# A change to a kernel

A Trainium2 kernel in raw Bass. Each change is traced through the code before it is run; then its result is given, and at the end why.

## The inputs

From the reference program:

~~~python
D_MODEL = 1024
BATCH = 1
SEQ = 256
DEPTH = 2
DEC_BATCH = 1
DEC_SEQ = 1024
PAST_LEN = 256
GRID_W = 64
HEAD_DIM = 64
A_HEADS = 8
A_KV_HEADS = 2
A_GROUP = A_HEADS // A_KV_HEADS
A_WIDTH = A_HEADS * HEAD_DIM
B_HEADS = 4
B_QK_DIM = 32
B_V_DIM = 64
B_WIDTH = B_HEADS * B_V_DIM
C_HEADS = 4
C_DK = 32
C_DV = 64
C_WIDTH = C_HEADS * C_DV
GATE_RANK = 16
GLA_TAU = 16.0
CHUNK = 64
D_MIX = A_WIDTH + B_WIDTH + C_WIDTH
Q_BLOCK = 128
ROPE_THETA = 10000.0
EPS = 1e-6
IN_SIZES = (A_WIDTH, A_KV_HEADS * HEAD_DIM, A_KV_HEADS * HEAD_DIM,
            B_HEADS * 2 * B_QK_DIM, B_HEADS * 2 * B_QK_DIM, B_WIDTH,
            C_HEADS * C_DK, C_HEADS * C_DK, C_WIDTH, 2 * GATE_RANK, D_MIX)
IN_WIDTH = sum(IN_SIZES)
kernel_name = 'hybrid_diffusion_parallel_heads_step'
~~~

The reference program's inputs, by name, type and shape:

~~~text
x_prompt: float32 [1, 256, 1024]
x_sample: float32 [1, 1024, 1024]
c: float32 [1, 1024]
cache_a_k: float32 [1, 2, 2, 256, 64]
cache_a_v: float32 [1, 2, 2, 256, 64]
cache_b_k: float32 [1, 2, 4, 256, 64]
cache_b_v: float32 [1, 2, 4, 256, 64]
state_c_fwd: float32 [1, 2, 4, 32, 64]
state_c_bwd: float32 [1, 2, 4, 32, 64]
c_ctx: float32 [1024]
w_mod: float32 [2, 1024, 3072]
b_mod: float32 [2, 3072]
g_pre: float32 [2, 1024]
g_post: float32 [2, 1024]
w_in: float32 [2, 1024, 3104]
w_out: float32 [2, 1024, 1024]
a_q_gain: float32 [2, 64]
a_k_gain: float32 [2, 64]
b_lambda_q1: float32 [2, 32]
b_lambda_k1: float32 [2, 32]
b_lambda_q2: float32 [2, 32]
b_lambda_k2: float32 [2, 32]
b_out_gain: float32 [2, 64]
c_gate_w_fwd: float32 [2, 16, 128]
c_gate_b_fwd: float32 [2, 128]
c_gate_w_bwd: float32 [2, 16, 128]
c_gate_b_bwd: float32 [2, 128]
c_out_gain: float32 [2, 64]
~~~

## The kernel

This version passes the check below. Parts that the changes do not touch are left out, as marked.

~~~python
from contextlib import ExitStack
import concourse.bass as bass
from concourse import mybir
F32 = mybir.dt.float32
F32R = mybir.dt.float32r
ACT = mybir.ActivationFunctionType
ALU = mybir.AluOpType
AX_X = mybir.AxisListType.X
P = 128
D_MODEL = 1024
DEPTH = 2
SEQ, DEC_SEQ, PAST = 256, 1024, 256
GRID_W = 64
HEAD_DIM = 64
A_HEADS, A_KV = 8, 2
B_HEADS, B_QK, B_V = 4, 32, 64
C_HEADS, C_DK, C_DV = 4, 32, 64
RANK, TAU = 16, 16.0
EPS = 1e-6
ROPE_THETA = 10000.0
KD = D_MODEL // P
TS = DEC_SEQ // P
TP = SEQ // P
T = TS + TP
TOK = T * P
NB = 512
Z_COLS = 3 * NB
# ... lines 28 to 30 left out
IN_WIDTH = U_COL0 + D_MODEL
BLOCKS = [("z", 2 * NB, NB), ("z", 0, NB), ("z", NB, NB), ("c", C_COL0, NB),
          ("u", U_COL0, NB), ("u", U_COL0 + NB, NB), ("lr", LR_COL0, P)]
Z_BLOCKS = 3
RING = 12
STAGES = 4
def tile_rows(t):
    return slice(t * P, (t + 1) * P)
class Chain:
    def __init__(self, eng, sem):
        self.eng, self.sem, self.n = eng, sem, 0
    def __call__(self, ins):
        self.n += 1
        ins.then_inc(self.sem, 1)
        self.eng.wait_ge(self.sem, self.n)
class ProjectionFront:
    def __init__(self, nc, ctx, l, io, per, s):
        self.l, self.io, self.per, self.s = l, io, per, s
        self.stage = ctx.enter_context(nc.sbuf_tensor("w_stage", [P, STAGES, NB], F32))
        self.xs = ctx.enter_context(nc.sbuf_tensor("x_tiles", [P, 2, D_MODEL], F32))
        self.xn = ctx.enter_context(nc.sbuf_tensor("x_normed", [P, D_MODEL], F32))
        self.ss = ctx.enter_context(nc.sbuf_tensor("x_stats", [P, 3, T], F32))
        self.tp = [ctx.enter_context(nc.psum_tensor(f"h_tr{i}", [P, KD, P], F32)) for i in range(2)]
    def load_x(self, sp, t):
        s, io = self.s, self.io
        if t >= 2:
            sp.wait_ge(s["p_xn"], t - 1)
        new, old, r = ((io["y_sample"], io["x_sample"], t * P) if t < TS
                       else (io["y_prompt"], io["x_prompt"], (t - TS) * P))
        with sp.If(self.l < 1):
            sp.dma_start(self.xs[:, t % 2, :], old[r:r + P, :]).then_inc(s[f"p_x{t % 2}"], 16)
        with sp.Else():
            sp.dma_start(self.xs[:, t % 2, :], new[r:r + P, :]).then_inc(s[f"p_x{t % 2}"], 16)
    def load_w(self, sp, first, end):
        s = self.s
        for n in range(first, min(end, KD * len(BLOCKS))):
            (_, c0, cols), k = BLOCKS[n // KD], n % KD
            if n >= STAGES:
                sp.wait_ge(s["p_wlo"], n - STAGES + 1)
            sp.dma_start(self.stage[:, n % STAGES, 0:cols],
                         self.io["w_in"][bass.ds(self.l, 1), k * P:(k + 1) * P, c0:c0 + cols].rearrange("a p n -> (a p) n")
                         ).then_inc(s[f"p_w{n % STAGES}"], 16)
    def square(self, act, t):
        s, ss = self.s, self.ss
        act.wait_ge(s[f"p_x{t % 2}"], 16 * (t // 2 + 1))
        if t:
            act.wait_ge(s["p_turned"], t)
        act.activation(self.xn[:, :], self.xs[:, t % 2, :], ACT.Square, accum_out=ss[:, 0, t:t + 1]).then_inc(s["p_sq"], 1)
        act.wait_ge(s["p_sq"], t + 1)
        act.activation(ss[:, 1, t:t + 1], ss[:, 0, t:t + 1], ACT.Sqrt, bias=self.per["eps"][:, :],
                       scale=1.0 / D_MODEL).then_inc(s["p_std"], 1)
    def norm_x(self, dve, t):
        s, ss = self.s, self.ss
        dve.wait_ge(s["p_std"], t + 1)
        dve.reciprocal(ss[:, 2, t:t + 1], ss[:, 1, t:t + 1]).then_inc(s["p_rstd"], 1)
        dve.wait_ge(s["p_rstd"], t + 1)
        dve.tensor_scalar(self.xn[:, :], self.xs[:, t % 2, :], ss[:, 2, t:t + 1], None, ALU.mult).then_inc(s["p_xn"], 1)
    def turn(self, pe, t):
        s = self.s
        pe.wait_ge(s["p_xn"], t + 1)
        if t >= 2:
            pe.wait_ge(s["p_h32"], t - 1)
        for k in range(KD):
            mm = pe.transpose(self.tp[t % 2][:, k, :], self.xn[:, k * P:(k + 1) * P], self.per["ident"][:, :])
        mm.then_inc(s["p_turned"], 1)
def modulation_block(nc, l, io, per, f, s):
    NT = 3 * KD
    PARTS = 3
    HEAD = 2 * D_MODEL
    with ExitStack() as ctx:
        def sb(name, shape, dt=F32):
            return ctx.enter_context(nc.sbuf_tensor(name, shape, dt))
# ... lines 103 to 112 left out
        acc = [ctx.enter_context(nc.psum_tensor(f"mod_acc{i}", [P, NB], F32)) for i in range(PARTS)]
        tr = ctx.enter_context(nc.psum_tensor("mod_tr", [P, NB], F32))
# ... lines 115 to 117 left out
        def layer(ap):
            return ap[bass.ds(l, 1)]
        @block.sync
        def _(sp):
            def load_w(k, c0, c1):
                sp.dma_start(w[:, k, c0:c1], io["w_mod"][bass.ds(l, 1), k * P:(k + 1) * P, c0:c1].rearrange("a p n -> (a p) n")
                             ).then_inc(s[f"m_w{k}" if c0 == 0 else f"m_g{k}"], 16)
            load_w(0, 0, HEAD)
            f.load_x(sp, 0)
            for k in range(1, KD):
                load_w(k, 0, HEAD)
            f.load_x(sp, 1)
            for k in range(KD):
                load_w(k, HEAD, 3 * D_MODEL)
            f.load_w(sp, 0, STAGES)
        @block.tensor
        def _(pe):
            def products(pair, first, end):
                for k in (2 * pair, 2 * pair + 1):
                    pe.wait_ge(s[f"m_w{k}" if first == 0 else f"m_g{k}"], 16)
                for a in range(first, end):
                    for c in range(2):
                        for r in range(2):
                            x = 32 * (2 * c + r)
                            n0 = (2 * a + c) * NB
                            mm = pe.matmul(acc[a][x:x + 32, :], cond[:, 2 * pair + r, :], w[:, 2 * pair + r, n0:n0 + NB],
                                           start=(pair == 0), stop=(pair == KD // 2 - 1), tile_position=(0, x))
                    if pair == KD // 2 - 1:
                        mm.then_inc(s["m_used"], 1)
            def turn(a):
                pe.wait_ge(s["m_evac"], a + 1)
                for m in range(NB // P):
                    mm = pe.matmul(cols[a][:, m, :, :].rearrange("p c g -> p (c g)"), parts[:, a, m * P:(m + 1) * P], per["sel"][:, :],
                                   start=True, stop=True)
                mm.then_inc(s["m_turned"], 1)
# ... lines 153 to 166 left out
        def _(act):
            C = C_HEADS * C_DK
# ... lines 169 to 193 left out
        def _(dve):
            do = Chain(dve, s["m_dve"])
            def both(ap, n):
                return ap.unsqueeze(1).broadcast_to([P, 2, n])
            def add_bias(out, a):
                for g in range(2):
                    do(dve.tensor_tensor(out[:, g, :].rearrange("p (c m) -> p c m", c=2), cols[a][:, :, :, g].rearrange("p m c -> p c m"),
                                         bcols[:, a * KD:(a + 1) * KD].rearrange("p (c m) -> p c m", c=2), ALU.add))
# ... lines 202 to 206 left out
            do(dve.tensor_tensor(prod[:, :, :], lams[:, 0:4:2, :], lams[:, 1:4:2, :], ALU.mult))
            dve.tensor_reduce(dots[:, :], prod[:, :, :], AX_X, ALU.add).then_inc(s["m_dot"], 2)
            dve.wait_ge(s["m_exp"], 1)
            do(dve.tensor_tensor(per["neg_lam"][:, :], dots[:, 1:2], dots[:, 0:1], ALU.subtract))
# ... lines 211 to 223 left out
def projection_block(nc, l, io, per, f, s):
    with ExitStack() as ctx:
        def sb(name, shape, dt=F32):
            return ctx.enter_context(nc.sbuf_tensor(name, shape, dt))
# ... lines 228 to 237 left out
        zp = [ctx.enter_context(nc.psum_tensor(f"z_acc{i}", [P, NB], F32)) for i in range(4)]
        block = ctx.enter_context(nc.Block())
        Zs, Us = io["Zs"], io["Us"]
        NW = KD * len(BLOCKS)
        def group(t):
            return 0 if t < TS else 1
# ... lines 244 to 255 left out
        U_BLOCK = [kind for kind, _, _ in BLOCKS].index("u")
        U_USE0 = first_use[U_BLOCK]
        def new_stores(slot, i):
            return sum(2 for j in range(slot, i, 3) if j % T >= TS and BLOCKS[j // T][1] > 0)
        def tok_block(tb):
            return slice(tb * NB, min((tb + 1) * NB, TOK))
        def free_ring(eng, n):
            b, k = divmod(n - RING, KD)
            if k < KD - 1:
                eng.wait_ge(s["p_wfree"], b * (KD - 1) + k + 1)
            else:
                eng.wait_ge(s["p_acc"], last_use[b] + 1)
# ... lines 268 to 282 left out
            def store_u(i):
                b, what, j = uses[i]
                q = Z_BLOCKS * T + i - U_USE0
                tb = tok_block(j)
                sp.wait_ge(s["p_ev"], i + 1)
                r0 = BLOCKS[b][1] - U_COL0 + int(what[1]) * P
                sp.dma_start(Us[r0:r0 + P, tb], zo[:, q % 3, 0:tb.stop - tb.start]).then_inc(s[f"p_out{q % 3}"], 16)
# ... lines 290 to 345 left out
            def hi_h(t):
                act.wait_ge(s["p_h32"], t + 1)
                act.copy(h_hi[:, :, tile_rows(t)], h32[:, :, :]).then_inc(s["p_hhi"], 1)
            def hi_w(n):
                cols = BLOCKS[n // KD][2]
                act.wait_ge(s[f"p_w{n % STAGES}"], 16 * (n // STAGES + 1))
                if n >= RING:
                    free_ring(act, n)
                act.copy(w_hi[:, n % RING, 0:cols], stage[:, n % STAGES, 0:cols]).then_inc(s["p_whi"], 1)
# ... lines 355 to 379 left out
            def head_std(i):
                if BLOCKS[i // T][1] > NB:
                    return
                heads = A_HEADS if BLOCKS[i // T][1] == 0 else A_KV
                n = i - T + 1
                act.wait_ge(s["p_hss"], n)
                act.activation(hst[:, i % 2, 1, 0:heads], hst[:, i % 2, 0, 0:heads], ACT.Sqrt, bias=per["eps"][:, :],
                               scale=1.0 / HEAD_DIM).then_inc(s["p_hstd"], 1)
# ... lines 388 to 410 left out
        def _(pool):
            for n in range(NW):
                cols = BLOCKS[n // KD][2]
                pool.wait_ge(s["p_whi"], n + 1)
                pool.tensor_tensor(w_lo[:, n % RING, 0:cols], stage[:, n % STAGES, 0:cols],
                                   w_hi[:, n % RING, 0:cols].bitcast(F32), ALU.subtract).then_inc(s["p_wlo"], 1)
        @block.vector
        def _(dve):
            do = Chain(dve, s["p_dve"])
            def affine(t):
                g = group(t)
                dve.wait_ge(s["p_turned"], t + 1)
                if t:
                    dve.wait_ge(s["p_h"], t)
                for k in range(KD):
                    ins = dve.tensor_scalar(h32[:, k, :], tp[t % 2][:, k, :], per["h_scale"][:, g, k:k + 1],
                                            per["h_shift"][:, g, k:k + 1], ALU.mult, ALU.add)
                ins.then_inc(s["p_h32"], 1)
            def lo_h(t):
                dve.wait_ge(s["p_hhi"], t + 1)
                dve.tensor_tensor(h_lo[:, :, tile_rows(t)], h32[:, :, :], h_hi[:, :, tile_rows(t)].bitcast(F32),
                                  ALU.subtract).then_inc(s["p_h"], 1)
            def heads_view(ap, heads):
                return ap.rearrange("p (h d) -> p h d", h=heads)
# ... lines 435 to 448 left out
            def head_sums(i):
                c0 = BLOCKS[i // T][1]
                if c0 > NB:
                    return
                heads = A_HEADS if c0 == 0 else A_KV
                dve.wait_ge(s["p_ev"], i + 1)
                w = heads * HEAD_DIM
                dve.tensor_reduce(hst[:, i % 2, 0, 0:heads], heads_view(tm[:, 0, 0:w], heads), AX_X,
                                  ALU.add).then_inc(s["p_hss"], 1)
            def finish_tile(i):
                b, t = divmod(i, T)
# ... lines 460 to 509 left out
CHUNK = 64
NC_S, NC_P = DEC_SEQ // CHUNK, SEQ // CHUNK
S_SLOTS = NC_S + 1 + NC_P + 1
def gla_block(nc, l, io, per, mid, att, s):
    CD, CV = C_HEADS * C_DK, C_HEADS * C_DV
    with ExitStack() as ctx:
        def sb(name, shape, dt=F32):
            return ctx.enter_context(nc.sbuf_tensor(name, shape, dt))
        def ps(name):
            return ctx.enter_context(nc.psum_tensor(name, [P, NB], F32))
# ... lines 520 to 537 left out
        oc = mid["oc"]
        def slot0(t):
            return 0 if t < TS else NC_S + 1
        def step_of(d, t, c):
            n = 2 * (t if t < TS else t - TS) + c
            chunks = NC_S if t < TS else NC_P
            return n if d == 0 else chunks - 1 - n
        backward = list(range(T - 1, TS - 1, -1)) + list(range(TS - 1, -1, -1))
        @block.sync
        def _(sp):
# ... lines 548 to 559 left out
            for d, name in enumerate(("new_state_c_fwd", "new_state_c_bwd")):
                for h in range(C_HEADS):
                    sp.dma_start(io[name][bass.ds(l, 1), h, :, :].rearrange("a x y -> (a x) y"),
                                 st[h * C_DK:(h + 1) * C_DK, d, S_SLOTS - 1, h * C_DV:(h + 1) * C_DV]).then_inc(s["g_new"], 16)
            sp.wait_ge(s["g_new"], 16 * 2 * C_HEADS)
        @block.tensor
        def _(pe):
# ... lines 567 to 575 left out
            def running_sums(t):
                if t == 2:
                    pe.wait_ge(s["g_gate"], 2)
                if t >= 2:
                    pe.wait_ge(s["g_exp"], t - 1)
                for d in range(2):
                    mm = pe.matmul(cum_ps[t % 2][:, d * P:(d + 1) * P], gate[:, t, d * CD:(d + 1) * CD], per["tri"][:, d, :],
                                   start=True, stop=True)
                mm.then_inc(s["g_cum"], 1)
# ... lines 585 to 634 left out
        def _(pool):
            def blockdiag(t):
                b = t % 2
                pool.wait_ge(s["g_qt"], t + 1)
                if t >= 2:
                    pool.wait_ge(s["g_at"], 2 * t - 2)
                for d in range(2):
                    ins = pool.tensor_tensor(qbd[:, b, d, :, :], qt[:, t, d, :].unsqueeze(1).broadcast_to([P, C_HEADS, P]),
                                             per["bdmask"][:, :].unsqueeze(2).broadcast_to([P, C_HEADS, P]), ALU.mult)
                ins.then_inc(s["g_qbd"], 1)
            pool.wait_ge(s["a_ones"], 4)
            split(pool, s, per, att, "A", 0, 0)
# ... lines 647 to 650 left out
        def _(act):
# ... lines 652 to 663 left out
            def exps(t):
# ... lines 665 to 674 left out
                for d in range(2):
                    for c in range(2):
                        cols = slice(c * CHUNK, (c + 1) * CHUNK)
                        ins = act.activation(ex[:, b, 2, d, cols], cum[:, d, cols], ACT.Exp, scale=-1.0 / TAU,
                                             bias=lc[:, b, d, c:c + 1])
                ins.then_inc(s["g_exp"], 1)
            exps(0)
            for t in range(T):
# ... lines 683 to 692 left out
        def _(dve):
# ... lines 694 to 709 left out
            def both(ap):
                return ap.unsqueeze(1).broadcast_to([P, 2, P])
            def scale_qk(t):
                b = t % 2
                dve.wait_ge(s["g_exp"], t + 1)
                if t >= 2:
                    dve.wait_ge(s["g_at"], 2 * t - 2)
                q, k = both(per["cqT"][:, tile_rows(t)]), both(per["ckT"][:, tile_rows(t)])
                dve.scalar_tensor_tensor(out=qt[:, t, :, :], in0=q, scalar=float(C_DK) ** -0.5, in1=ex[:, b, 0, :, :],
                                         op0=ALU.mult, op1=ALU.mult).then_inc(s["g_qt"], 1)
                dve.tensor_tensor(kt[:, b, 0, :, :], k, ex[:, b, 1, :, :], ALU.mult)
                dve.tensor_tensor(kt[:, b, 1, :, :], k, ex[:, b, 2, :, :], ALU.mult).then_inc(s["g_mul"], 1)
            def advance(d, t, c):
                n = slot0(t) + step_of(d, t, c)
                do(dve.scalar_tensor_tensor(out=st[:, d, n + 1, :], in0=st[:, d, n, :], scalar=el[:, t, d, c:c + 1],
                                            in1=st[:, d, n + 1, :], op0=ALU.mult, op1=ALU.add))
            scale_qk(0)
            for t in range(T):
                b = t % 2
                for d in range(2):
                    dve.wait_ge(s["g_at"], 2 * t + d + 1)
                    if t >= 2:
                        dve.wait_ge(s["g_o"], t - 1)
                    dve.tensor_tensor(am[:, b, d, :, :], at_ps[d][:, :].rearrange("p (h i) -> p h i", h=C_HEADS),
                                      per["tri"][:, d, :].unsqueeze(1).broadcast_to([P, C_HEADS, P]),
                                      ALU.mult).then_inc(s["g_am"], 1)
                if t + 1 < T:
                    scale_qk(t + 1)
                dve.wait_ge(s["g_ds"], t + 1)
                for c in range(2):
                    for d in range(2):
                        dst = st[:, d, slot0(t) + step_of(d, t, c) + 1, :].rearrange("p (h e) -> p h e", h=C_HEADS)
                        ins = dve.tensor_tensor(dst, ds_ps[c][:, d * CV:(d + 1) * CV].rearrange("p (h e) -> p h e", h=C_HEADS),
                                                per["bdmask"][:, :].unsqueeze(2).broadcast_to([P, C_HEADS, C_DV]), ALU.mult)
                ins.then_inc(s["g_dsm"], 1)
                dve.wait_ge(s["g_dsm"], t + 1)
                if t == 0:
                    dve.wait_ge(s["g_st0"], 16 * 2 * C_HEADS)
                for c in range(2):
                    advance(0, t, c)
            def join(n):
                t = backward[n]
                dve.wait_ge(s["g_inter"], n + 1)
                dve.tensor_tensor(oc[:, t, :], cum_ps[n % 2][:, 0:CV], oi[:, t, :], ALU.add).then_inc(s["g_oc"], 1)
            dve.wait_ge(s["g_oi"], T)
            for n, t in enumerate(backward):
                advance(1, t, 1)
                advance(1, t, 0)
                dve.sem_inc(s["g_bwd"], 1)
                if n == TP - 1:
                    dve.sem_inc(s["g_chain"], 1)
                if n >= 2:
                    join(n - 2)
            join(T - 2)
            join(T - 1)
KT = (PAST + DEC_SEQ + SEQ) // P
KT_S = (PAST + DEC_SEQ) // P
KEYS = KT * P
STEPS = KT_S + 1
PROMPT_AT = 5
TILE_AT = (0, 1, 2, 3, 4, None, 5, 6, 7, 8, 9)
GROUPS = ((0, 1), (2, 3), (4, 5), (6, 7), (8, 9))
LAST = 10
UNITS = 2 * A_HEADS
PREP = 30
PREP_Q, PREP_MAX, PREP_LAST = 3, 6, 27
NPB = 6
DIRECT = 1
SCORE_BANKS, WORK_BANKS = 3, 4
CHUNKS = 2 * KT_S + 1
PROMPT_USE = 20
SLOTS = (((0, 2), (2, 2), (4, 2)), ((6, 2), (8, 3), (11, 2)), ((13, 2), (15, 3), (18, 2)), ((20, 2), (22, 3), (25, 2)))
QK_W = {"A": HEAD_DIM, "B": B_QK}
SPLIT_CHAIN = {"A": 4, "B": 5}
def attention_front(nc, ctx):
    def sb(name, shape, dt=F32):
        return ctx.enter_context(nc.sbuf_tensor(name, shape, dt))
    return {
        "kraw": {u: sb(f"k_raw{u}", [P, KT, QK_W[u]]) for u in "AB"},
        "qraw": {u: sb(f"q_raw{u}", [P, T, QK_W[u]]) for u in "AB"},
        "v": {u: sb(f"v{u}", [P, KT, HEAD_DIM]) for u in "AB"},
        "kst": {u: sb(f"k_stack{u}", [P, KT, P], F32R) for u in "AB"},
        "qst": {u: sb(f"q_stack{u}", [P, T, P], F32R) for u in "AB"},
        "qst2": sb("q_stackA2", [P, T, P], F32R)}
def fresh(u, h):
    return u == "B" or h % (A_HEADS // A_KV) == 0
def raw_loads(u, h):
    return sum(48 if fresh(u, x) else 16 for x in range(h + 1))
def v_loads(u, h):
    return sum(32 for x in range(h + 1) if fresh(u, x))
def load_part(sp, s, l, io, u, dst, h, what, sem):
    w = HEAD_DIM if what == "v" else QK_W[u]
    if u == "A":
        kv = h // (A_HEADS // A_KV)
        c = {"q": h * HEAD_DIM, "k": A_HEADS * HEAD_DIM + kv * HEAD_DIM,
             "v": (A_HEADS + A_KV) * HEAD_DIM + kv * HEAD_DIM}[what]
    else:
        base, nb = (A_HEADS + 2 * A_KV) * HEAD_DIM, B_HEADS * 2 * B_QK
# ... lines 808 to 811 left out
    if what != "q":
        cache = io[f"cache_{u.lower()}_{what}"]
        head = h // (A_HEADS // A_KV) if u == "A" else h // 2
        c0 = (h % 2) * B_QK if (u == "B" and what == "k") else 0
        src = cache[bass.ds(l, 1), bass.ds(head, 1), :, bass.ds(c0, w)].rearrange("a b (t p) d -> p (a b t) d", p=P)
        sp.dma_start(dst[:, 0:first, 0:w], src).then_inc(s[sem], 16)
def load_qk(sp, s, l, io, att, u, h):
    if fresh(u, h):
        load_part(sp, s, l, io, u, att["kraw"][u], h, "k", f"a_raw{u}")
    load_part(sp, s, l, io, u, att["qraw"][u], h, "q", f"a_raw{u}")
def load_v(sp, s, l, io, att, u, h):
    if fresh(u, h):
        load_part(sp, s, l, io, u, att["v"][u], h, "v", f"a_v{u}")
def split(pool, s, per, att, u, h, chain0):
    n = [0]
    def do(ins):
        n[0] += 1
        ins.then_inc(s["a_pool"], 1)
        pool.wait_ge(s["a_pool"], chain0 + n[0])
    def copy(dst, src):
        one = per["one"][:, :].unsqueeze(2).broadcast_to(list(src.shape))
        return pool.tensor_tensor(dst, src, one, ALU.mult)
# ... lines 834 to 838 left out
    if u == "A":
        do(pool.tensor_tensor(ks[:, :, w:2 * w], k, ks[:, :, 0:w].bitcast(F32), ALU.subtract))
        do(copy(qs[:, :, w:2 * w], qs[:, :, 0:w].bitcast(F32)))
        ins = pool.tensor_tensor(att["qst2"][:, :, 0:w], q, qs[:, :, 0:w].bitcast(F32), ALU.subtract)
    else:
        do(pool.tensor_tensor(ks[:, :, 2 * w:3 * w], k, ks[:, :, 0:w].bitcast(F32), ALU.subtract))
        do(copy(ks[:, :, w:2 * w], ks[:, :, 0:w].bitcast(F32)))
        do(copy(qs[:, :, 2 * w:3 * w], qs[:, :, 0:w].bitcast(F32)))
        ins = pool.tensor_tensor(qs[:, :, w:2 * w], q, qs[:, :, 0:w].bitcast(F32), ALU.subtract)
    ins.then_inc(s[f"a_split{u}"], 1)
def split_lo(pool, s, att, u, h):
    w = QK_W[u]
    k, q, ks, qs = att["kraw"][u][:, :, :], att["qraw"][u][:, :, :], att["kst"][u], att["qst"][u]
    pool.wait_ge(s[f"a_hi{u}"], h)
    k_lo = ks[:, :, w:2 * w] if u == "A" else ks[:, :, 2 * w:3 * w]
    q_lo = att["qst2"][:, :, 0:w] if u == "A" else qs[:, :, w:2 * w]
    if fresh(u, h):
        pool.tensor_tensor(k_lo, k, ks[:, :, 0:w].bitcast(F32), ALU.subtract)
    pool.tensor_tensor(q_lo, q, qs[:, :, 0:w].bitcast(F32), ALU.subtract).then_inc(s[f"a_split{u}"], 1)
def attention_block(nc, l, io, per, mid, att, s):
    A, B = "A", "B"
    SCALE = {A: float(HEAD_DIM) ** -0.5, B: float(B_QK) ** -0.5}
    with ExitStack() as ctx:
        def sb(name, shape, dt=F32):
            return ctx.enter_context(nc.sbuf_tensor(name, shape, dt))
        v, kst, qst, qst2 = att["v"], att["kst"], att["qst"], att["qst2"]
        kT = {u: sb(f"kT{u}", [P, KEYS], F32R) for u in (A, B)}
        kT2 = sb("kTA2", [P, KEYS], F32R)
        qT = {u: sb(f"qT{u}", [P, TOK], F32R) for u in (A, B)}
        qT2 = {u: sb(f"qT2{u}", [P, TOK], F32R) for u in (A, B)}
        pr = sb("probs", [P, NPB, DEC_SEQ])
        acc = sb("prob_sums", [P, 2, DEC_SEQ])
        nmx = sb("neg_max_parts", [P, T, 3])
        rs = sb("recip_sums", [P, NB])
        rsp = sb("recip_prompt", [P, P])
        csq = sb("c_squares", [P, 2, C_HEADS * C_DV])
        stats = sb("c_stats", [P, 3, T, C_HEADS])
        sc = [ctx.enter_context(nc.psum_tensor(f"scores{i}", [P, NB], F32)) for i in range(SCORE_BANKS)]
        ob = ctx.enter_context(nc.psum_tensor("att_out", [P, NB], F32))
        wk = [ctx.enter_context(nc.psum_tensor(f"work{i}", [P, NB], F32)) for i in range(WORK_BANKS)]
        block = ctx.enter_context(nc.Block())
        m_cols = {A: qst2[:, :, HEAD_DIM], B: qst[B][:, :, 3 * B_QK]}
        def of_unit(p):
            return "AB"[p % 2], p // 2
        def summed(p):
            return KT_S - DIRECT
        def adds(p, i):
            before = sum(summed(x) - 1 for x in range(p))
            j = len([t for t in TILE_AT[:i + 1] if t is not None and t < summed(p)])
            return before + max(j - 1, 1)
        def chunk(p, i, c=0):
            return p * CHUNKS + 2 * i + c - (1 if i > PROMPT_AT else 0)
        def exps_done(p, i):
            return chunk(p, i, 0 if i == PROMPT_AT else 1) + 1
        def wanted(p, i):
            u, h = of_unit(p)
            return i >= PREP_Q or fresh(u, h)
        uses = [("prep", 0, i) for i in range(PREP) if wanted(0, i)]
        for p in range(UNITS):
            nxt = [("prep", p + 1, i) for i in range(PREP) if wanted(p + 1, i)] if p + 1 < UNITS else []
            at = len([x for x in nxt if x[2] < PROMPT_USE])
            uses += nxt[:at] + [("prompt", p, 0)] + nxt[at:] + [("sums", p, 0)]
        place = {x: n for n, x in enumerate(uses)}
        by_act = {n for n, (kind, p, i) in enumerate(uses) if kind == "prep" and (i < PREP_Q or i >= PREP_LAST)}
        act_count, work_count = [0], [0]
        for n, x in enumerate(uses):
            act_count.append(act_count[-1] + (n in by_act))
            work_count.append(work_count[-1] + (x[0] == "prep"))
        def prep_use(p, i):
            return place["prep", p, i]
        def prompt_use(p):
            return place["prompt", p, 0]
        def sums_use(p):
            return place["sums", p, 0]
        def worked(p, i):
            return work_count[prep_use(p, i) + 1]
        def wait_read(eng, x):
            if x in by_act:
                eng.wait_ge(s["a_wkact"], act_count[x + 1])
            else:
                eng.wait_ge(s["a_wkdve"], x + 1 - act_count[x + 1])
        def work_bank(eng, x):
            if x >= WORK_BANKS:
                wait_read(eng, x - WORK_BANKS)
            return wk[x % WORK_BANKS]
        def halves(t):
            return [(slice(c * HEAD_DIM, (c + 1) * HEAD_DIM), slice(c * t, (c + 1) * t)) for c in range(2)]
        @block.sync
        def _(sp):
            su, wst = output_front(per)
            for t in range(2):
                load_su(sp, s, io, su, t)
            for k in range(2):
                load_wo(sp, s, l, io, wst, k)
            for p in range(UNITS - 2):
                u, h = of_unit(p)
                sp.wait_ge(s[f"a_split{u}"], h + 1)
                load_qk(sp, s, l, io, att, u, h + 1)
                sp.wait_ge(s["a_pv"], (p + 1) * STEPS)
                load_v(sp, s, l, io, att, u, h + 1)
        @block.gpsimd
        def _(pool):
            for p in range(UNITS):
                u, h = of_unit(p)
                for j in range(1, summed(p)):
# ... lines 944 to 947 left out
                    if j == 1:
                        if p >= 2:
                            pool.wait_ge(s["a_sum"], p - 1)
                        ins = pool.tensor_tensor(a, pr[:, (n - 1) % NPB, :], pr[:, n % NPB, :], ALU.add)
                    else:
                        pool.wait_ge(s["a_add"], adds(p, i) - 1)
                        ins = pool.tensor_tensor(a, a, pr[:, n % NPB, :], ALU.add)
                    ins.then_inc(s["a_add"], 1)
                    if j == 6 and p + 2 < UNITS:
                        split_lo(pool, s, att, u, h + 1)
        @block.tensor
        def _(pe):
            def prep(p, i):
# ... lines 961 to 974 left out
                elif i < PREP_MAX or i >= PREP_LAST:
                    g = i - (PREP_Q if i < PREP_MAX else PREP_LAST)
                    src = qst2 if u == A and i >= PREP_LAST else qst[u]
                    for t in range(4 * g, min(4 * g + 4, T)):
                        mm = pe.matmul(bank[:, (t - 4 * g) * P:(t - 4 * g + 1) * P], src[:, t, :], per["ident_r"][:, :],
# ... lines 980 to 1012 left out
            def weigh(p, i):
# ... lines 1014 to 1017 left out
                if i == 0:
                    pe.wait_ge(s[f"a_v{u}"], v_loads(u, h))
                    pe.wait_ge(s["a_out"], p + 1)
                j = TILE_AT[i]
                if j is not None:
# ... lines 1023 to 1034 left out
            def sums(p):
                bank = work_bank(pe, sums_use(p))
                for j in range(summed(p), KT_S):
                    last = pr[:, (p * STEPS + TILE_AT.index(j)) % NPB, :]
                    for rows, q in halves(NB):
                        pe.matmul(bank[rows, :], per["ones"][:, :], last[:, q], start=(j == summed(p)), stop=False)
                pe.wait_ge(s["a_add"], adds(p, LAST))
                for rows, q in halves(NB):
                    mm = pe.matmul(bank[rows, :], per["ones"][:, :], acc[:, p % 2, q], start=False, stop=True)
                mm.then_inc(s["a_sum"], 1)
            def pieces(p, first, n):
                if p < UNITS:
                    for i in range(first, first + n):
                        if wanted(p, i):
                            prep(p, i)
            def ahead(p, i):
                for c in range(1 if i == PROMPT_AT else 2):
                    scores(p, i, c)
            def run_unit(p):
                nxt = p + 1
                for g in range(len(GROUPS) - 1):
                    for piece, step in zip(SLOTS[g], GROUPS[g + 1]):
                        pieces(nxt, *piece)
                        ahead(p, step)
                    pieces(nxt, *SLOTS[g][-1])
                    for i in GROUPS[g]:
                        weigh(p, i)
                ahead(p, LAST)
                for i in GROUPS[-1]:
                    weigh(p, i)
                pieces(nxt, PREP_LAST, PREP - PREP_LAST)
                weigh(p, LAST)
                sums(p)
                if nxt < UNITS:
                    for i in GROUPS[0]:
                        ahead(nxt, i)
            for i in range(PREP):
                prep(0, i)
            for i in GROUPS[0]:
                ahead(0, i)
            for p in range(UNITS):
                run_unit(p)
        @block.scalar
        def _(act):
            def stand(p, i):
# ... lines 1080 to 1082 left out
                if i < PREP_Q:
                    cols = slice(i * NB, (i + 1) * NB)
                    ins = act.copy(kT[u][:, cols], bank[:, :])
                    if u == A:
                        ins = act.copy(kT2[0:HEAD_DIM, cols], bank[0:HEAD_DIM, :])
                else:
                    g = i - PREP_LAST
                    cols = slice(g * NB, min((g + 1) * NB, TOK))
                    ins = act.copy(qT2[u][:, cols], bank[:, 0:cols.stop - cols.start])
                ins.then_inc(s["a_wkact"], 1)
            def exps(p, i):
                u, h = of_unit(p)
                n = p * STEPS + i
                if n >= NPB:
                    po, before = divmod(n - NPB, STEPS)
                    act.wait_ge(s["a_pv"], n - NPB + 1)
                    act.wait_ge(s["a_add"], adds(po, before))
                    j = TILE_AT[before]
                    if j is not None and j >= summed(po):
                        act.wait_ge(s["a_sum"], po + 1)
                for c in range(1 if i == PROMPT_AT else 2):
                    m = chunk(p, i, c)
                    act.wait_ge(s["a_scores"], m + 1)
                    act.activation(pr[:, n % NPB, c * NB:(c + 1) * NB], sc[m % SCORE_BANKS][:, :], ACT.Exp,
                                   scale=SCALE[u]).then_inc(s["a_exp"], 1)
            def split_hi(u, h):
# ... lines 1109 to 1120 left out
            def run_unit(p):
                u, h = of_unit(p)
                nxt = p + 1 if p + 1 < UNITS else None
                for i in range(STEPS):
                    exps(p, i)
# ... lines 1126 to 1130 left out
                        if i == LAST:
                            for x in range(PREP_LAST, PREP):
                                stand(nxt, x)
                    elif i == PROMPT_AT:
                        act.wait_ge(s["g_css"], 1)
                        act.activation(stats[:, 1, :, :], stats[:, 0, :, :], ACT.Sqrt, bias=per["eps"][:, :],
                                       scale=1.0 / C_DV).then_inc(s["g_cstd"], 1)
                    if i == PROMPT_AT and p + 2 < UNITS:
                        split_hi(u, h + 1)
            for i in range(PREP):
                if i < PREP_Q or i >= PREP_LAST:
                    stand(0, i)
            for p in range(UNITS):
                run_unit(p)
        @block.vector
        def _(dve):
            def maxima(p):
                u, h = of_unit(p)
                for i in range(PREP_Q, PREP_MAX):
                    cols = slice((i - PREP_Q) * NB, min((i - PREP_Q + 1) * NB, TOK))
                    dve.wait_ge(s["a_work"], worked(p, i))
                    dve.tensor_copy(qT[u][:, cols], wk[prep_use(p, i) % WORK_BANKS][:, 0:cols.stop - cols.start]
                                    ).then_inc(s["a_wkdve"], 1)
                for i in range(PREP_MAX, PREP_LAST):
                    if p and i == PROMPT_USE:
                        prompt_output(p - 1)
                    m = i - PREP_MAX
                    bank = wk[prep_use(p, i) % WORK_BANKS]
                    dve.wait_ge(s["a_work"], worked(p, i))
                    if m < 2 * TS:
                        dst, src = nmx[:, m // 2, m % 2:m % 2 + 1], bank[:, :]
                    else:
                        q0 = 2 * (m - 2 * TS)
                        dst = nmx[:, q0:q0 + 2, 2] if q0 < TS else m_cols[u][:, TS:T]
                        src = bank[:, :].rearrange("p (t n) -> p t n", t=2)
                    dve.tensor_reduce(dst, src, AX_X, ALU.max, negate=True).then_inc(s["a_wkdve"], 1)
                wait_read(dve, prep_use(p, PREP_LAST - 1))
                dve.tensor_reduce(m_cols[u][:, 0:TS], nmx[:, 0:TS, :], AX_X, ALU.min).then_inc(s["a_nm"], 1)
            def weighted(p, o, r, first, n):
                u, h = of_unit(p)
                for c, (rows, _) in enumerate(halves(n)):
                    cols = slice(first + c * n, first + (c + 1) * n)
                    if u == A:
                        d0 = (h % 2) * HEAD_DIM
                        ins = dve.tensor_tensor(mid["oa"][d0:d0 + HEAD_DIM, h // 2, cols], o[rows, 0:n], r[rows, 0:n], ALU.mult)
                    else:
                        bh, half = divmod(h, 2)
                        d0 = (bh % 2) * HEAD_DIM
                        dst = mid["ob"][d0:d0 + HEAD_DIM, half, bh // 2, cols]
                        if half:
                            ins = dve.scalar_tensor_tensor(out=dst, in0=o[rows, 0:n], scalar=per["neg_lam"][rows, 0:1],
                                                           in1=r[rows, 0:n], op0=ALU.mult, op1=ALU.mult)
                        else:
                            ins = dve.tensor_tensor(dst, o[rows, 0:n], r[rows, 0:n], ALU.mult)
                return ins
            def prompt_output(p):
                bank = wk[prompt_use(p) % WORK_BANKS]
                dve.wait_ge(s["a_pv"], p * STEPS + PROMPT_AT + 1)
                dve.reciprocal(rsp[:, :], bank[:, P:2 * P]).then_inc(s["a_rs"], 1)
                dve.wait_ge(s["a_rs"], p + 1)
                weighted(p, bank, rsp, DEC_SEQ, P).then_inc(s["a_wkdve"], 1)
            def output(p):
                dve.wait_ge(s["a_sum"], p + 1)
                dve.reciprocal(rs[:, :], wk[sums_use(p) % WORK_BANKS][:, :]).then_inc(s["a_wkdve"], 1)
                wait_read(dve, sums_use(p))
                weighted(p, ob, rs, 0, NB).then_inc(s["a_out"], 1)
            def gla_norm():
                do = Chain(dve, s["g_norm"])
                oc = mid["oc"]
                for t in range(0, T, 2):
                    do(dve.tensor_tensor(csq[:, :, :], oc[:, t:t + 2, :], oc[:, t:t + 2, :], ALU.mult))
                    ins = dve.tensor_reduce(stats[:, 0, t:t + 2, :], csq[:, :, :].rearrange("p t (h e) -> p t h e", h=C_HEADS), AX_X,
                                            ALU.add)
                    if t + 2 < T:
                        do(ins)
                ins.then_inc(s["g_css"], 1)
                dve.wait_ge(s["g_cstd"], 1)
                do(dve.reciprocal(stats[:, 2, :, :], stats[:, 1, :, :]))
                o4 = oc[:, :, :].rearrange("p t (h e) -> p (t h) e", h=C_HEADS)
                r3 = stats[:, 2, :, :].rearrange("p t h -> p (t h)").unsqueeze(2).broadcast_to([P, T * C_HEADS, C_DV])
                do(dve.tensor_tensor(o4, o4, r3, ALU.mult))
                do(dve.tensor_tensor(o4, o4, per["gains"][:, 3, :].unsqueeze(1).broadcast_to([P, T * C_HEADS, C_DV]), ALU.mult))
            dve.memset(kT2[HEAD_DIM:, :].bitcast(F32), 0.0).then_inc(s["a_out"], 1)
            dve.wait_ge(s["a_out"], 1)
            dve.memset(kT2[HEAD_DIM:HEAD_DIM + 2, :].bitcast(F32), 1.0)
            maxima(0)
            for p in range(UNITS - 1):
                maxima(p + 1)
                output(p)
            gla_norm()
            prompt_output(UNITS - 1)
            output(UNITS - 1)
def output_front(per):
    su = per["cv"][:, :, :].rearrange("p t c -> p (t c)")[:, 0:2 * D_MODEL].rearrange("p (b k t) -> p b k t", b=2, k=KD)
    return su, [per["cqT"], per["ckT"]]
def load_su(sp, s, io, su, t):
    sp.dma_start(su[:, t % 2, :, :], io["Us"][:, tile_rows(t)].rearrange("(k p) t -> p k t", p=P)).then_inc(s[f"o_su{t % 2}"], 16)
def load_wo(sp, s, l, io, wst, k):
    sp.dma_start(wst[k % 4][:, 0:D_MODEL], io["w_out"][bass.ds(l, 1), k * P:(k + 1) * P, :].rearrange("a p n -> (a p) n")
                 ).then_inc(s[f"o_w{k % 4}"], 16)
def output_block(nc, l, io, per, mid, s):
    KA, KB, KC = 4, 2, 2
    with ExitStack() as ctx:
        def sb(name, shape, dt=F32):
            return ctx.enter_context(nc.sbuf_tensor(name, shape, dt))
# ... lines 1236 to 1249 left out
        tp = [ctx.enter_context(nc.psum_tensor(f"c_tr{i}", [P, KC, P], F32)) for i in range(2)]
        bs = [ctx.enter_context(nc.psum_tensor(f"b_sums{i}", [P, KB, P], F32)) for i in range(2)]
        yp = [ctx.enter_context(nc.psum_tensor(f"y_acc{i}", [P, D_MODEL], F32)) for i in range(2)]
        block = ctx.enter_context(nc.Block())
        def group(t):
            return 0 if t < TS else 1
        BY_VECTOR = (2, 5)
        def wait_lo(eng, k):
            if k in BY_VECTOR:
                eng.wait_ge(s["o_wlo_dve"], BY_VECTOR.index(k) + 1)
            else:
                eng.wait_ge(s["o_wlo"], len([j for j in range(k + 1) if j not in BY_VECTOR]))
        def lo_part(eng, k):
            eng.wait_ge(s["o_whi"], k + 1)
            eng.tensor_tensor(w_lo[:, k, :], wst[k % 4][:, 0:D_MODEL], w_hi[:, k, :].bitcast(F32),
                              ALU.subtract).then_inc(s["o_wlo_dve" if k in BY_VECTOR else "o_wlo"], 1)
        @block.sync
        def _(sp):
            def next_su(t):
                sp.wait_ge(s["o_mix"], t - 1)
                load_su(sp, s, io, su, t)
            def load_x(t):
                if t >= 2:
                    sp.wait_ge(s["o_y"], t - 1)
                new, old, r = ((io["y_sample"], io["x_sample"], t * P) if t < TS
                               else (io["y_prompt"], io["x_prompt"], (t - TS) * P))
                with sp.If(l < 1):
                    sp.dma_start(xt[:, t % 2, :], old[r:r + P, :]).then_inc(s[f"o_x{t % 2}"], 16)
                with sp.Else():
                    sp.dma_start(xt[:, t % 2, :], new[r:r + P, :]).then_inc(s[f"o_x{t % 2}"], 16)
            def store(t):
                dst, r = (io["y_sample"], t * P) if t < TS else (io["y_prompt"], (t - TS) * P)
                sp.wait_ge(s["o_y"], t + 1)
                sp.dma_start(dst[r:r + P, :], yt[:, t % 2, :]).then_inc(s[f"o_st{t % 2}"], 16)
# ... lines 1284 to 1303 left out
        def _(pe):
            def turn(t):
                if t >= 2:
                    pe.wait_ge(s["o_mix"], t - 1)
                for k in range(KC):
                    mm = pe.transpose(tp[t % 2][:, k, :], mid["oc"][:, t, k * P:(k + 1) * P], per["ident"][:, :])
                mm.then_inc(s["o_turned"], 1)
                pe.wait_ge(s["o_bsq"], t + 1)
                if t >= 2:
                    pe.wait_ge(s["o_bstd"], t - 1)
                pe.matmul(bs[t % 2][:, :, :].rearrange("p k t -> p (k t)"), per["pair_ones"][:, :],
                          bsq[:, :, :].rearrange("p k t -> p (k t)"), start=True, stop=True).then_inc(s["o_bss"], 1)
# ... lines 1316 to 1335 left out
            def b_std(t):
                act.wait_ge(s["o_bss"], t + 1)
                if t >= 2:
                    act.wait_ge(s["o_bn"], t - 1)
                act.activation(bst[:, t % 2, :, :], bs[t % 2][:, :, :], ACT.Sqrt, bias=per["eps"][:, :],
                               scale=1.0 / B_V).then_inc(s["o_bstd"], 1)
            def hi(t):
                act.wait_ge(s["o_mix"], t + 1)
                if t >= 2:
                    act.wait_ge(s["o_acc"], t - 1)
                act.copy(m_hi[:, t % 2, :, :], mx[:, :, :]).then_inc(s["o_mhi"], 1)
            def w_split(k):
                act.wait_ge(s[f"o_w{k % 4}"], 16 * (k // 4 + 1))
                act.copy(w_hi[:, k, :], wst[k % 4][:, 0:D_MODEL]).then_inc(s["o_whi"], 1)
# ... lines 1350 to 1374 left out
        def _(pool):
            for k in range(KD):
                if k not in BY_VECTOR:
                    lo_part(pool, k)
        @block.vector
        def _(dve):
            do = Chain(dve, s["o_dve"])
            def b_diff(t):
                o = mid["ob"]
                if t:
                    dve.wait_ge(s["o_bss"], t)
                do(dve.tensor_tensor(bd[:, t % 2, :, :], o[:, 0, :, tile_rows(t)], o[:, 1, :, tile_rows(t)], ALU.add))
                dve.tensor_tensor(bsq[:, :, :], bd[:, t % 2, :, :], bd[:, t % 2, :, :], ALU.mult).then_inc(s["o_bsq"], 1)
# ... lines 1388 to 1401 left out
            def lo(t):
                dve.wait_ge(s["o_mhi"], t + 1)
                dve.tensor_tensor(m_lo[:, t % 2, :, :], mx[:, :, :], m_hi[:, t % 2, :, :].bitcast(F32),
                                  ALU.subtract).then_inc(s["o_mlo"], 1)
            def finish(t):
                b, g = t % 2, group(t)
                dve.wait_ge(s["o_std"], t + 1)
                do(dve.reciprocal(yst[:, 2, t:t + 1], yst[:, 1, t:t + 1]))
                dve.wait_ge(s["o_gp"], 16 * 2)
                dve.scalar_tensor_tensor(out=yt[:, b, :], in0=yp[b][:, :], scalar=yst[:, 2, t:t + 1], in1=gp[:, g, :],
                                         op0=ALU.mult, op1=ALU.mult).then_inc(s["o_y1"], 1)
                dve.wait_ge(s["o_y1"], t + 1)
                dve.wait_ge(s[f"o_x{b}"], 16 * (t // 2 + 1))
                dve.tensor_tensor(yt[:, b, :], yt[:, b, :], xt[:, b, :], ALU.add).then_inc(s["o_y"], 1)
            b_diff(0)
            b_diff(1)
# ... lines 1418 to 1431 left out
def prologue_block(nc, io, per, s):
    with ExitStack() as ctx:
        crow = ctx.enter_context(nc.sbuf_tensor("cond_rows", [2 * KD, P], F32))
        tr = ctx.enter_context(nc.psum_tensor("cond_tr", [P, NB], F32))
# ... lines 1436 to 1444 left out
        def _(sp):
            for dst, src in loads:
                sp.dma_start(dst, src).then_inc(s["c_load"], 16)
        @block.vector
        def _(dve):
# ... lines 1450 to 1458 left out
            dve.tensor_tensor(per["sel"][:, :].rearrange("p (c g) -> p c g", c=2), eye[:, :, 0, 0:2], eye[:, :, 1, 0:2],
                              ALU.add).then_inc(s["c_set"], 1)
            dve.wait_ge(s["c_set"], 8)
            for r in range(2):
# ... lines 1463 to 1465 left out
        def _(pe):
            pe.wait_ge(s["c_load"], 16 * len(loads))
            pe.transpose(tr[:, 0:2 * KD], crow[:, :], per["ident"][0:2 * KD, 0:2 * KD]).then_inc(s["c_tr"], 1)
        @block.scalar
        def _(act):
            act.wait_ge(s["c_tr"], 1)
            act.activation(per["cond"][:, :, :].rearrange("p k g -> p g k"), tr[:, 0:2 * KD].rearrange("p (g k) -> p g k", g=2),
                           ACT.Silu).then_inc(s["c_silu"], 1)
            act.wait_ge(s["c_silu"], 1)
SEMS = (["c_load", "c_set", "c_tr", "c_silu"]
# ... lines 1476 to 1485 left out
def program(nc, io):
    with ExitStack() as ctx:
        def sb(name, shape, dt=F32):
            return ctx.enter_context(nc.sbuf_tensor(name, shape, dt))
        s = {n: ctx.enter_context(nc.semaphore(n)) for n in SEMS}
        per = {
            "ident": sb("ident", [P, P]), "ident_r": sb("ident_r", [P, P], F32R), "tri": sb("tri", [P, 2, P]), "bdmask": sb("bdmask", [P, C_HEADS]),
            "cosA": sb("cosA", [P, TS, HEAD_DIM]), "sinA": sb("sinA", [P, TS, HEAD_DIM]),
            "cosB": sb("cosB", [P, TS, B_QK]), "sinB": sb("sinB", [P, TS, B_QK]),
            "ones": sb("ones", [P, HEAD_DIM]), "pair_ones": sb("pair_ones", [P, P]), "b_gain": sb("b_gain", [P, 1]),
            "cond": sb("cond", [P, KD, 2]), "sel": sb("sel", [P, 4]), "eps": sb("eps", [P, 1]), "one": sb("one", [P, 1]),
            "gains": sb("gains", [P, 4, HEAD_DIM]), "neg_lam": sb("neg_lam", [P, 1]),
            "h_scale": sb("h_scale", [P, 2, KD]), "h_shift": sb("h_shift", [P, 2, KD]), "post": sb("post", [P, 2, KD]),
            "gate_w": sb("gate_w", [2 * RANK + 1, 2 * C_HEADS * C_DK]), "lrT": sb("lrT", [2 * RANK + 1, TOK]),
            "cqT": sb("cqT", [P, TOK]), "ckT": sb("ckT", [P, TOK]), "cv": sb("cv", [P, T, C_HEADS * C_DV]),
        }
        io["Zs"] = nc.dram_tensor("z_scratch", [TOK, Z_COLS], F32).ap()
        io["Us"] = nc.dram_tensor("u_scratch", [D_MODEL, TOK], F32).ap()
        io["Gs"] = nc.dram_tensor("post_scratch", [2, D_MODEL], F32).ap()
        prologue_block(nc, io, per, s)
        with nc.Fori(0, DEPTH) as l:
            with ExitStack() as start:
                f = ProjectionFront(nc, start, l, io, per, s)
                modulation_block(nc, l, io, per, f, s)
                projection_block(nc, l, io, per, f, s)
            with ExitStack() as branch:
                mid = {n: branch.enter_context(nc.sbuf_tensor(n, shape, F32)) for n, shape in (
                    ("oa", [P, A_HEADS * HEAD_DIM // P, TOK]), ("ob", [P, 2, B_HEADS * B_V // P, TOK]), ("oc", [P, T, C_HEADS * C_DV]))}
                with ExitStack() as front:
                    att = attention_front(nc, front)
                    gla_block(nc, l, io, per, mid, att, s)
                    attention_block(nc, l, io, per, mid, att, s)
                output_block(nc, l, io, per, mid, s)
            nc.all_engine_barrier(sems_to_clear=range(s[SEMS[4]].num, s[SEMS[-1]].num + 1))
_OUTS = {"y_prompt": (1, SEQ, D_MODEL), "y_sample": (1, DEC_SEQ, D_MODEL),
# ... lines 1521 to 1531 left out
    def rope(d):
        half = d // 4
        freq = (f(ROPE_THETA) ** (-np.arange(half, dtype=f) / f(half))).astype(f)
        cos, sin = [], []
        for pos in (t // GRID_W, t % GRID_W):
            ang = pos.astype(f)[:, None] * freq[None, :]
            cos += [np.cos(ang), np.cos(ang)]
            sin += [-np.sin(ang), np.sin(ang)]
        return np.stack([np.concatenate(cos, 1), np.concatenate(sin, 1)]).astype(f)
# ... lines 1541 to 1543 left out
def kernel(**inputs):
# ... lines 1545 to 1549 left out
    for name, a in {**inputs, **shape_constants()}.items():
        a = np.ascontiguousarray(a)
        arrays[f"in_{name}"] = a
        io[name] = nc.dram_tensor(f"in_{name}", a.shape, mybir.dt.from_np(a.dtype), kind="ExternalInput").ap()
    for name, shape in _OUTS.items():
        io[name] = nc.dram_tensor(f"out_{name}", shape, F32, kind="ExternalOutput").ap()
# ... lines 1556 to 1564 left out
~~~

## The check

Each version is built for the chip and then run in the instruction-level simulator with its race detector on. The run must end, and the outputs must be finite and agree with the reference within bounds. A version can fail by a data race, a semaphore race, a deadlock, NaN or inf, wrong values, a read of memory that it has not written, or a refusal by the build. The simulator fills memory that was never written with NaN and refuses most reads of bytes that still belong to an earlier tile.

## Change 1, to the kernel above

~~~diff
--- before.py
+++ after.py
@@ -768,17 +768,17 @@
 STEPS = KT_S + 1
 PROMPT_AT = 5
 TILE_AT = (0, 1, 2, 3, 4, None, 5, 6, 7, 8, 9)
-GROUPS = ((0, 1), (2, 3), (4, 5), (6, 7), (8, 9))
+GROUPS = ((0, 1), (2, 3, 4), (5, 6, 7), (8, 9))
 LAST = 10
 UNITS = 2 * A_HEADS
 PREP = 30
 PREP_Q, PREP_MAX, PREP_LAST = 3, 6, 27
-NPB = 6
+NPB = 8
 DIRECT = 1
 SCORE_BANKS, WORK_BANKS = 3, 4
 CHUNKS = 2 * KT_S + 1
-PROMPT_USE = 20
-SLOTS = (((0, 2), (2, 2), (4, 2)), ((6, 2), (8, 3), (11, 2)), ((13, 2), (15, 3), (18, 2)), ((20, 2), (22, 3), (25, 2)))
+PROMPT_USE = 27
+SLOTS = (((0, 2), (2, 2), (4, 2), (6, 2)), ((8, 2), (10, 2), (12, 2), (14, 3)), ((17, 3), (20, 3), (23, 4)))
 QK_W = {"A": HEAD_DIM, "B": B_QK}
 SPLIT_CHAIN = {"A": 4, "B": 5}
 def attention_front(nc, ctx):
@@ -870,8 +870,7 @@
         acc = sb("prob_sums", [P, 2, DEC_SEQ])
         nmx = sb("neg_max_parts", [P, T, 3])
         rs = sb("recip_sums", [P, NB])
-        rsp = sb("recip_prompt", [P, P])
-        csq = sb("c_squares", [P, 2, C_HEADS * C_DV])
+        rsp, csq = rs[:, 0:P], rs[:, :].rearrange("p (t c) -> p t c", t=2)
         stats = sb("c_stats", [P, 3, T, C_HEADS])
         sc = [ctx.enter_context(nc.psum_tensor(f"scores{i}", [P, NB], F32)) for i in range(SCORE_BANKS)]
         ob = ctx.enter_context(nc.psum_tensor("att_out", [P, NB], F32))
@@ -1152,8 +1151,6 @@
                     dve.tensor_copy(qT[u][:, cols], wk[prep_use(p, i) % WORK_BANKS][:, 0:cols.stop - cols.start]
                                     ).then_inc(s["a_wkdve"], 1)
                 for i in range(PREP_MAX, PREP_LAST):
-                    if p and i == PROMPT_USE:
-                        prompt_output(p - 1)
                     m = i - PREP_MAX
                     bank = wk[prep_use(p, i) % WORK_BANKS]
                     dve.wait_ge(s["a_work"], worked(p, i))
@@ -1166,6 +1163,8 @@
                     dve.tensor_reduce(dst, src, AX_X, ALU.max, negate=True).then_inc(s["a_wkdve"], 1)
                 wait_read(dve, prep_use(p, PREP_LAST - 1))
                 dve.tensor_reduce(m_cols[u][:, 0:TS], nmx[:, 0:TS, :], AX_X, ALU.min).then_inc(s["a_nm"], 1)
+                if p:
+                    prompt_output(p - 1)
             def weighted(p, o, r, first, n):
                 u, h = of_unit(p)
                 for c, (rows, _) in enumerate(halves(n)):
~~~

### Trace

1. The hunks, in order.
   - `GROUPS` becomes (0,1),(2,3,4),(5,6,7),(8,9). `NPB` goes from 6 to 8, so `probs` has 8 slots of 4096 bytes. `PROMPT_USE` becomes 27 and `SLOTS` is redrawn with three rows.
   - `rsp` and `csq` become views of `rs`: `rs[:, 0:P]` and the whole of `rs` as [P, 2, 256].
   - The call `prompt_output(p - 1)` leaves the loop over preps 6..26.
   - That call returns at the end of `maxima`, after the `a_nm` increment.

2. Does each prep run exactly once, in the order of `uses`?
   - `run_unit` takes g = 0, 1, 2. Row 0 gives 0..7 around steps 2,3,4. Row 1 gives 8,9 / 10,11 / 12,13 / 14..16 around steps 5,6,7. Row 2 gives 17..19 / 20..22 / 23..26 around steps 8,9.
   - Then come `ahead(p, LAST)`, weigh 8,9, preps 27..29, weigh 10 and `sums`. Each row has one more piece than its group has steps, so `zip` drops only the trailing piece, which is issued separately.
   - Step 5 is weighed in g = 2, after prep 26 and before 27. `uses` with `PROMPT_USE = 27` gives 0..26, prompt, 27..29, sums. The orders agree.

3. Does the Vector queue read the banks in that same order? `wait_read` counts `a_wkdve` as `x + 1 - act_count[x + 1]`. The Vector engine reads preps 3..26 of p+1, then the prompt of p, then its sums bank. `wait_read(dve, prep_use(p, 26))` comes before the prompt read, and its count matches exactly the reads issued by then. No value is off by one.

4. Can the four work banks deadlock?
   - Prep 27 needs the bank of 24, 28 that of 25, and 29 that of 26; all are Vector reads before `prompt_output`.
   - `sums(p)` needs the prompt bank, since prompt,27,28,29,sums are five consecutive uses. `prompt_output(p)` waits for `a_pv` at p*11+6, which weigh 5 supplies before `sums`.
   - Preps 0..7 of p+1 now precede weigh 0 of unit p. The Vector engine reads 3..7 after `output(p-1)`, which needs `a_sum` p, already issued. Weigh 0 needs `a_out` p+1 from that same `output`. No cycle appears.
   - The exact positions of `stand` for preps 0..2 are left out. The new order has issued scores through step 4 before prep 6, where the old had issued step 3.

5. Can the `probs` ring block or be overwritten?
   - `exps` at n waits for `a_pv` n-7 and for the addition. Step 8 of a unit reuses step 0's slot, and weigh 0 is issued before scores 8.
   - Scores of step 7 are issued before weigh 2. Their three score banks need exps of steps 5 and 6, whose slots were step 8 or 9 of the previous unit, already weighed.
   - Step 10's slot is reused at step 7 of the next unit, with `a_sum` po+1. `sums(po)` precedes that unit's scores 2 onward. Of its unit's exps, Pool's tile 0 and 1 addition needs only 0 and 1.
   - Tile 9 sits in slot (11p+10) % 8 and `sums` indexes it with the same `NPB`.

6. Does the larger buffer fit? Bytes per partition.
   - `per`: 26672 up to and including `ckT`, plus 10240 for `cv`, is 36912. `mid` is 20480+20480+10240 = 51200. The front is 8448+6144+12288+10240+5120 = 42240.
   - The attention block: 12288+6144+10240+10240+32768+8192+120+2048+480 = 82520.
   - The total is 212872. The Trainium skill's SBUF page gives about 208 KiB usable, that is 212992, so 120 bytes remain.
   - Padding of the tiny tensors could consume that: rounding to 32 bytes would add 152. No printed line shows such rounding, so this remains a risk and not a finding. Unmerged, the scratch would have added 2560 and passed the limit.

7. Are the views legal? `rsp` is an AP, and both `rsp[:, :]` and `r[rows, 0:n]` with n = 128 stay inside it. `csq` is 2×256 = 512 fp32, exactly `rs`. The later rearrange "p t (h e)" splits a contiguous 256. Every view is written before it is read, by `reciprocal` or by the square.

8. Is the shared `rs` ordered in the ordinary units?
   - `prompt_output(p)` overwrites `rs[:, 0:128]` after `output(p-1)` read it. It waits for `a_pv` of step 5, behind weigh 0, which waits for the `a_out` of `output(p-1)`. Ordered.
   - `output(p)` overwrites all of `rs` after `weighted` read `rsp`. It waits for `a_sum` p+1, and `sums(p)` waited for the prompt bank's `a_wkdve`, which comes from that `weighted`. Ordered.

9. And at the tail?
   - After `output(14)` the first `csq` square follows the two `weighted` reads of `rs` with no wait. This is write-after-read on one engine.
   - The final `csq` reduction raises `g_css`, Scalar answers with `g_cstd`, and only then does `prompt_output(15)` write.
   - For `output(15)`, `sums(15)` has sums(14) and prompt 15 just before it, so its bank is that of prep 28 and `a_sum` does not cover the prompt read. This too is write-after-read on the Vector queue alone.
   - The PSUM page calls this queue strict FIFO, and the Vector page describes a drain before the next op. Its measured hazard is a read after a write seeing stale data, and it warns that an op which is not held starts earlier. Here the earlier op streams its reads ahead of the later op's writes at the same addresses. The reads of new values are all waited for: `a_rs`, `wait_read`, and `do` on the squares.

10. Do the late prompt read and the larger groups alter the other operands? `neg_lam`, `oa` and `ob` keep their writers. `kT`, `qT` and the maxima column of p+1 belong to the other unit kind than p. The prompt bank receives no new use before `sums(p)`, which waits, so its columns survive.

11. Weighing. Counts, order and ring all close. Three doubts remain: the 120-byte margin, the placement of the unseen `stand` lines, and the two same-queue overwrites at the tail. The riskiest new access is the `csq` square over `rs` right after `output(14)`. What closes it is the in-order Vector queue, not a semaphore, so a strict detector could call it a data race. The forecast is a pass, held with moderate confidence.

Verdict before the run: it passes the check (chance of passing: 57 in 100).

### Result

The version was refused by the build.

~~~text
AssertionError: ran out of SBUF while allocating tensor c_stats (dt.float32[128, 3, 10, 4]); need 480B, have 288B (base=229056, top=229344)
  line 1560, in kernel: program(nc, io)
  line 1516, in program: attention_block(nc, l, io, per, mid, att, s)
  line 874, in attention_block: stats = sb("c_stats", [P, 3, T, C_HEADS])
  line 863, in sb: return ctx.enter_context(nc.sbuf_tensor(name, shape, dt))
~~~

## Trying a fix

`c_stats` needs 3·10·4 fp32 = 480 bytes per partition; from base 229056 to top 229344 only 288 remain, so 192 are missing. Raising `NPB` from 6 to 8 adds 8192 bytes to `probs`; merging `rsp` and `csq` into `rs` returns 2560. Step 6 expected 120 spare bytes and flagged rounding only as a risk. Rounding is likely 152 of the difference; the rest is not visible in printed lines. A repair must supply 192 bytes and keep eight slots. After `gla_block`, `output_front` uses 2048 of 2560 fp32 in `cv` and 1024 of 1280 in `cqT` and `ckT`. Those tails hold `csq` exactly, `stats` and `rsp`. Moving all three also removes the unguarded reuse of `rs` from step 9, which a fix of space alone would leave.

~~~diff
--- before.py
+++ after.py
@@ -871,6 +871,6 @@
         nmx = sb("neg_max_parts", [P, T, 3])
         rs = sb("recip_sums", [P, NB])
-        rsp, csq = rs[:, 0:P], rs[:, :].rearrange("p (t c) -> p t c", t=2)
-        stats = sb("c_stats", [P, 3, T, C_HEADS])
+        rsp, csq = per["ckT"][:, D_MODEL:D_MODEL + P], per["cv"][:, TS:T, :]
+        stats = per["cqT"][:, D_MODEL:D_MODEL + 3 * T * C_HEADS].rearrange("p (a t h) -> p a t h", a=3, t=T)
         sc = [ctx.enter_context(nc.psum_tensor(f"scores{i}", [P, NB], F32)) for i in range(SCORE_BANKS)]
         ob = ctx.enter_context(nc.psum_tensor("att_out", [P, NB], F32))
~~~

`c_stats` was the last SBUF allocation of the attention block, so the other tensors now fit with 288 bytes left. The three views are disjoint from the early loads into `cv`, `cqT` and `ckT`, and the GLA readers end before this block. `rs` is ordered again by `a_sum` and `a_out`, and `rsp` by the wait in `sums`. A left-out line using a tail, or the unseen `stand` positions under the new groups, could still fail. Chance of passing: 77 in 100.

The patched version passed the check.

The run confirms that the block fits once its last allocation is gone; the patched version was not run on a chip. The patch cures the space fault, adds no waits and keeps eight slots and the new groups. It gives up only the sharing of `rs`, using idle tails instead. Moving `stats` alone would close the shortage. No run tested `csq` and `rsp` alone, so the need for those moves is not proven. The try called everything beyond the rounding invisible, but 32 of those 160 bytes can be read from the message, whose top lies that far below 224 KiB.

## Why change 1 failed

An allocation must end at or below the top that the message gives; that is the message's own rule. `c_stats` would end at 229536, past that top. Before the change the same line ended at 223904, because the net growth of 5632 bytes was absent, and 5440 bytes were free. The Trainium skill's SBUF page reserves 16384 bytes for DMA scratch, which accounts for most of the gap between the printed sum without `c_stats` and the base.

On a chip. The build refuses this version, so no program exists and nothing reaches a chip.

The trace in hindsight. Step 6 went wrong. Its byte sum is right for the printed shapes, but it took "about 208 KiB" as exactly 212992 and left its own rounding figure as "a risk and not a finding". That figure alone overruns the remaining 120 bytes by 32. Six `per` tensors of 4 or 16 bytes contribute 144 of it, and `nmx` contributes 8. The message's top is also 32 bytes below 224 KiB, so even that limit was slightly generous. An unpadded sum this close should have led to refusal as the forecast.

Step 9 closed two overwrites of `rs` on strict FIFO and on reads streaming ahead of the next op's writes. The latter is an inference of the trace, not a wait in the code. Whether the detector objects to them was not run, since the build stopped first and the patched version gives `rsp` and `csq` their own bytes. The closing of step 8 survives a recount.

To carry over. When a change deepens an SBUF buffer, whether or not it merges scratch to pay for it, sum every live tensor with each one rounded to 32 bytes, and treat a remaining margin below about 160 bytes under 208 KiB as a likely refusal. Here 128 bytes stay unexplained after the rounding, and the message's top is 32 bytes below 224 KiB. By the same count the patched version has 448 bytes of margin, of which 288 are really free.
